# Hybrid layer: gated spatial mixing, recurrent matrix memory, convolutional feed-forward, final norm

A Trainium2 kernel in raw Bass, and a series of changes to it. Each change is traced through the code, then its result is given.

The kernel streams weight slots through two `raw` buffers. The scalar engine writes each slot's high part to `whi`, the vector engine writes the remainder to `wlo` (`whi_last` and `wlo_last` for the last slot; the gate slot's remainder goes to other columns of `whi[0]`), and the tensor engine multiplies both parts into two alternating `out_ps` tensors. The semaphores `w_loaded`, `w_hi`, `w_lo`, `done` and `evac` count slots and order load, split, matmul and evacuation. Many SBUF tensors are placed by hand at fixed offsets and share bytes in different phases, while `trp` and `aux` in PSUM hold transposes and column sums. At the end the last tile is handled in two column parts: squares are summed with ones-matmuls, a scale is formed, and the vector engine and GpSimd share the tiles of `y`, which are stored by DMA.

## The inputs

The reference program's inputs, by name, type and shape:

~~~text
x_prompt: float32 [1, 512, 1024]
x_sample: float32 [8, 1, 1024]
state_mlstm_C: float32 [1, 8, 4, 256, 128]
state_mlstm_n: float32 [1, 8, 4, 128]
state_mlstm_m: float32 [1, 8, 4]
state_ffn_conv: float32 [1, 8, 2, 5632]
w_in: float32 [1, 1024, 7176]
b_igate: float32 [1, 4]
b_fgate: float32 [1, 4]
g_norm1: float32 [1, 1024]
g_vnorm: float32 [1, 1024]
w_spatial: float32 [1, 4, 128, 128]
b_spatial: float32 [1, 4, 128]
w_branch_a: float32 [1, 1024, 1024]
w_branch_b: float32 [1, 1024, 1024]
w_out: float32 [1, 1024, 1024]
g_norm2: float32 [1, 1024]
w_up: float32 [1, 1024, 5632]
conv_w: float32 [1, 3, 5632]
conv_b: float32 [1, 5632]
w_down: float32 [1, 2816, 1024]
g_final: float32 [1024]
~~~

## The kernel

This version passes the check below. Parts that the changes do not touch are left out, as marked.

~~~python
from contextlib import ExitStack
import concourse.bass as bass
from concourse import mybir
F32 = mybir.dt.float32
F32R = mybir.dt.float32r
ALU = mybir.AluOpType
ACT = mybir.ActivationFunctionType
AX_X = mybir.AxisListType.X
P = 128
D_MODEL, SEQ, NB = 1024, 512, 8
NH, DK, DV = 4, 128, 256
NG, D_FF, CONV_W = 4, 2816, 3
EPS = 1e-6
TOK = SEQ + NB
HALF = TOK // 2
KT = D_MODEL // P
NC = SEQ // P
FT = D_FF // P
DVA = DV + 1
BIG = -3.0e38
S_FIRST = 0
S_GATE = 2
S_VB = 1
S_Q = S_VB + 8
S_U = S_Q + NH
S_K = S_U + 8
S_V = S_K + NH
S_O = S_V + 8
S_BY = S_O + 8
S_AY = S_BY + 16
S_WO = S_AY + 16
S_UP = S_WO + 8
S_DN = S_UP + 2 * FT
DN_CUTS = (0, 8, 15, 22)
N_SLOTS = S_DN + 3 * KT
PARTS = (slice(0, 280), slice(280, TOK))
Y_DVE = (5, 6)
CH = 120
XN_AT = ((), (), (), (), (0, 1), (2, 3), (4, 5), (6, 7))
WARM = 10
GW = 64
W_CUTS = (0, 2, 4, 8)
B_VB, B_SP, B_K, B_V, B_UNIT = 0, 8, 16, 20, 28
ROWB = 2 * NH * DK
ROW = ROWB + 4 * NH
class At:
    def __init__(self, c, i=None, s=0):
        self.c, self.i, self.s = c, i, s
    def __call__(self, extra=0):
        return self.c + extra if self.i is None else self.i * self.s + (self.c + extra)
    def half(self, extra=0):
        return self.c // 2 + extra if self.i is None else self.i * (self.s // 2) + (self.c // 2 + extra)
    def plus(self, k):
        return At(self.c + k, self.i, self.s)
def hybrid_layer(nc, ins, outs):
    with ExitStack() as ctx:
        base = nc.sbuf_base + 64 - nc.sbuf_base % 64
        ARENA = 190528
        fence = ctx.enter_context(nc.sbuf_tensor("arena", [P, (ARENA + 64) // 4], F32))
        assert fence is not None
        def at(name, shape, offset, dt=F32):
            return nc.alloc_sbuf_tensor_at(name, shape, dt, offset=base + offset)
        def sb(name, shape, dt=F32):
            return ctx.enter_context(nc.sbuf_tensor(name, shape, dt))
        def sem(name):
            return ctx.enter_context(nc.semaphore(name))
        XB = KT * TOK * 4
# ... lines 68 to 105 left out
        LAST = (DN_CUTS[3] - DN_CUTS[2]) * P
# ... lines 107 to 122 left out
        lf = at("lf", [NH, TOK], G0 + 4160)
        bcum = at("bcum", [NH, SEQ], G0 + 6240)
        mmax = at("mmax", [NH, SEQ], G0 + 8288)
        g3 = at("g3", [P, SEQ], G0 + 10336)
        lfe = at("lfe", [NH, TOK], G0 + 12384)
        nmm = at("nmm", [NH, SEQ], G0 + 14464)
        ghi = at("ghi", [32 + NH, TOK], G0 + 14464)
        glo = at("glo", [32 + NH, TOK], G0 + 12384)
        assert Q0 + 41152 <= 165952
        xres = at("xres", [P, KT, TOK], Q0)
        acth = at("acth", [P, FT, TOK], Q0, F32R)
        R0 = 165952
        raw = [at(f"raw{t}", [P, KT * P], R0 + 4096 * t) for t in range(2)]
        whi = [at(f"whi{t}", [P, KT * P], R0 + 8192 + 4096 * t, F32R) for t in range(2)]
        wlo = [at(f"wlo{t}", [P, KT * P], R0 + 16384 + 4096 * t, F32R) for t in range(2)]
        assert R0 + 24576 == ARENA
        ident = sb("ident", [P, P])
        ones = sb("ones", [P, P])
        maskmin = sb("maskmin", [P, P])
        sp_at = nc.sbuf_base + 64 - nc.sbuf_base % 64
        sp_place = sb("sp_place", [P, 4160 // 4])
        assert sp_place is not None
        row2 = nc.alloc_sbuf_tensor_at("row2", [P, ROWB], F32, offset=sp_at)
        ws = nc.alloc_sbuf_tensor_at("ws", [P, NG, P], F32, offset=sp_at)
        bs = nc.alloc_sbuf_tensor_at("bs", [P, NG, P], F32, offset=sp_at + 2048)
# ... lines 148 to 158 left out
        def st(name, shape, offset):
            return nc.alloc_sbuf_tensor_at(name, shape, F32, offset=stage_at + offset)
# ... lines 161 to 169 left out
        def spare(name, offset):
            return nc.alloc_sbuf_tensor_at(name, [P, P], F32, offset=sp_at + offset)
# ... lines 172 to 190 left out
        ssq = sb("ssq", [P, KT, NB])
        mixs = sb("mixs", [P, KT, NB])
        us = sb("us", [P, KT, NB])
        ks = sb("ks", [P, NH, NB])
        vs = sb("vs", [P, NB, KT])
        hs = sb("hs", [P, NB, KT])
        cq = sb("cq", [P, KT])
        srt = sb("srt", [NB, 12, NH])
        nd = sb("nd", [P, 2, 3])
        out_ps = [ctx.enter_context(nc.psum_tensor(f"out{t}", [P, 2, 512], F32)) for t in range(2)]
        trp = [ctx.enter_context(nc.psum_tensor(f"trp{t}", [P, NC, P], F32)) for t in range(2)]
        aux = ctx.enter_context(nc.psum_tensor("aux", [P, 2, 512], F32))
        def gate_cols(t, part=0):
            return t[:, :].rearrange("p (k m) -> p k m", k=KT)[:, :, part * GW:(part + 1) * GW]
        def vb_slot(j):
            return At(S_FIRST + j if j < 2 else S_VB + j)
        def piece(q):
            return slice(W_CUTS[q] * P, W_CUTS[q + 1] * P)
        scratch = nc.dram_tensor("scratch", (NB, ROW), F32).ap()
        maxima = nc.dram_tensor("maxima", (NH, SEQ), F32).ap()
        s_x = [sem(f"x_loaded{k}") for k in range(KT)]
        s_fw = [[sem(f"first_w{t}_loaded{q}") for q in range(2)] for t in range(2)]
        s_fh = sem("first_w_hi")
        s_fl = sem("first_w_lo")
        s_g = sem("gains_loaded")
# ... lines 216 to 304 left out
        s_x2f = sem("result_ready")
        s_sqf = sem("result_squared")
        s_xg = sem("results_gained")
        s_wh = sem("last_slot_hi")
        s_wl = sem("last_slot_lo")
        s_half = sem("last_halves_done")
        s_sqs = sem("first_half_squares_summed")
        s_accf = sem("final_sums")
        s_ssf = sem("final_broadcast")
        s_stdf = sem("final_std")
        s_rf = sem("final_scale")
        s_rp = sem("final_scale_in_psum")
        s_dg = sem("final_scale_diagonal")
        s_sp = sem("final_scale_spread")
        s_y = sem("y_dve")
        s_yp = sem("y_pool")
        s_out = sem("outputs_stored")
        s_yout = sem("y_stored")
        s_mp = sem("memory_prepared")
        def evacuated(eng, n):
            eng.wait_ge(evac[n.c % 2], n.half(2))
        block = ctx.enter_context(nc.Block())
        @block.sync
        def _(sp):
            def load(n, src, width=KT * P):
                p = n.c % 2
                if n.c >= 2:
                    sp.wait_ge(w_lo, n(-1))
                sp.dma_start(raw[p][:, 0:width], src).then_inc(w_loaded[p], 16)
            def load_slots(first, last):
                with sp.Fori(0, (last - first) // 2) as i:
                    for t in range(2):
                        n = At(first + t, i, 2)
                        load(n, wp[n()])
                if (last - first) % 2:
                    load(At(last - 1), wp[last - 1])
            wp = ins["w_slots"]
            def first_load(t, q):
                sp.dma_start(raw[t][:, piece(q)], wp[1 + t][:, piece(q)])\
                    .then_inc(s_fw[t][q] if q < 2 else w_loaded[t], 16)
            sp.dma_start(gains[:, :, :], ins["gains"]).then_inc(s_g, 16)
            for q, after in ((0, (1, 2)), (1, (3, 4)), (2, (5, 6, 7))):
                first_load(0, q)
                first_load(1, q)
                for k in after:
                    sp.dma_start(x0[:, k, :], ins["x_all"][:, k, :]).then_inc(s_x[k], 16)
            load(At(S_GATE), wp[0])
            load_slots(3, S_K)
            sp.wait_ge(s_xn, KT)
            for b in range(4):
                sp.dma_start(c_ring[:, b, :, :], ins["C_state"][b]).then_inc(s_cl[b], 16)
                load(At(S_K + b), wp[S_K + b])
            load_slots(S_V, S_O)
            sp.wait_ge(s_scr, 16)
            sp.dma_start(sc[:, :, :], scratch[:, ROWB:ROW].unsqueeze(0).broadcast_to([P, NB, 4 * NH])).then_inc(s_scal, 16)
            def load_row(b):
                sp.dma_start(rows[b % 4][:, :], scratch[b:b + 1, 0:ROWB].broadcast_to([P, ROWB])).then_inc(s_bc[b % 4], 16)
            for b in range(3):
                load_row(b)
                load(At(S_O + b), wp[S_O + b])
            sp.wait_ge(tr_done, B_UNIT)
            load_row(3)
            load(At(S_O + 3), wp[S_O + 3])
            for b in range(NB):
                t = b % 4
                sp.wait_ge(s_cn, b + 2)
                sp.dma_start(outs["C_sample"][b], c_ring[:, t, :, :]).then_inc(s_cs[t], 16)
                load(At(S_O + 4 + b), wp[S_O + 4 + b])
                if b + 4 < NB:
                    load_row(b + 4)
                    sp.wait_ge(s_cs[t], 16)
                    sp.dma_start(c_ring[:, t, :, :], ins["C_state"][b + 4]).then_inc(s_cl[t], 16)
            load_slots(S_O + 4 + NB, S_DN)
            with sp.Fori(0, KT // 2) as i:
                for s in range(6):
                    a, b = DN_CUTS[s % 3], DN_CUTS[s % 3 + 1]
                    load(At(S_DN + s, i, 6), ins["w_dn"][i * 2 + s // 3, :, a * P:b * P], (b - a) * P)
            def store_y(a, j0, j1):
                sp.dma_start(outs["y"][:, j0:j1, PARTS[a]], y[:, j0:j1, PARTS[a]]).then_inc(s_yout, 16)
            sp.wait_ge(s_y, Y_DVE[0])
            store_y(0, 0, Y_DVE[0])
            sp.wait_ge(s_yp, KT - Y_DVE[0])
            store_y(0, Y_DVE[0], KT)
            for j0, j1 in ((0, 2), (2, 4), (4, Y_DVE[1])):
                sp.wait_ge(s_y, Y_DVE[0] + j1)
                store_y(1, j0, j1)
            sp.wait_ge(s_yout, 16 * 7)
        @block.scalar
        def _(act):
            def A(out, in_, func=ACT.Copy, **kw_):
                return act.activation(out, in_, func, **kw_)
            def split(n, width=KT * P):
                p = n.c % 2
                act.wait_ge(w_loaded[p], n.half(1) * 16)
                if n.c >= 2:
                    act.wait_ge(done, n())
                A(whi[p][:, 0:width], raw[p][:, 0:width]).then_inc(w_hi, 1)
            def ready(n):
                act.wait_ge(done, n(2))
            def apart():
                act.wait_ge(done, 1)
            def both(t):
                return t.rearrange("p (a b) -> p a b", a=2)
            def out2(n):
                return out_ps[n.c % 2][:, :, 0:HALF]
            def smp(n):
                return out_ps[n.c % 2][:, 1, HALF - NB:HALF]
            def table_of_sqrt():
                A(unused[:, :], eps[:, :], ACT.Sqrt)
            act.dma_start(x0[:, 0, :], ins["x_all"][:, 0, :]).then_inc(s_x[0], 16)
            act.dma_start(gb[:, :], ins["gate_b"]).then_inc(s_const, 16)
            act.wait_ge(s_init, 1)
            table_of_sqrt()
            def first_hi(t, q):
                if q < 2:
                    act.wait_ge(s_fw[t][q], 16)
                else:
                    act.wait_ge(w_loaded[t], 16)
                A(whi[t][:, piece(q)], raw[t][:, piece(q)]).then_inc(s_fh if q < 2 else w_hi, 1)
            act.wait_ge(s_g, 16)
            for k in range(KT):
                act.wait_ge(s_x[k], 16)
                A(xuh[:, k, :], x0[:, k, :], scale=gains[:, 0, k:k + 1]).then_inc(s_xuh, 1)
                if k in (0, 2, 4):
                    first_hi(0, k // 2)
                    first_hi(1, k // 2)
            for k in range(KT):
                if k == 4:
                    act.wait_ge(w_loaded[0], 32)
                    act.wait_ge(done, At(S_GATE)())
                    A(gate_cols(whi[0]), gate_cols(raw[0])).then_inc(w_hi, 1)
                    A(both(ftmp[0][:, :]), out2(At(S_FIRST))).then_inc(evac[0], 1)
                A(xsq[:, k, :], x0[:, k, :], ACT.Square).then_inc(s_sq, 1)
            split(At(S_VB + 2))
            ready(At(S_FIRST + 1))
            A(both(ftmp[1][:, :]), out2(At(S_FIRST + 1))).then_inc(evac[1], 1)
            act.wait_ge(s_ss1, 1)
            act.wait_ge(s_init, 1)
            A(both(rbc1[:, :]), aux[:, :, 0:HALF], ACT.Sqrt, bias=eps[:, :], scale=1.0 / D_MODEL).then_inc(s_std, 1)
            ready(At(S_GATE))
            A(both(glo[:, :]), out_ps[0][GW:GW + 32 + NH, :, 0:HALF])
            A(both(ghi[:, :]), out_ps[0][0:32 + NH, :, 0:HALF]).then_inc(evac[0], 1)
            def normed_hi(k):
                act.wait_ge(s_xr, k + 1)
                A(xh[:, k, :], x0[:, k, :], scale=gains[:, 0, k:k + 1]).then_inc(s_xh, 1)
            def vb_gelu(j):
                if j < 2:
                    act.wait_ge(s_v0, j + 1)
                else:
                    evacuated(act, vb_slot(j))
                A(gvs[:, j, :], ftmp[j % 2][:, SEQ:TOK], ACT.Gelu_apprx_tanh)
                act.drain()
                A(ftmp[j % 2][:, :], ftmp[j % 2][:, :], ACT.Gelu_apprx_tanh).then_inc(s_vbg, 1)
            for j in range(2, 8):
                split(At(S_VB + j + 1))
                if j == 2:
                    vb_gelu(0)
                vb_gelu(j - 1)
                for k in XN_AT[j]:
                    normed_hi(k)
                if j == 4:
                    act.wait_ge(s_gr, 1)
                    act.wait_ge(s_const, 16)
                    A(lfe[:, :], fg[:, :], ACT.Abs, bias=gb[:, 1:2])
                    act.drain()
                    A(lfe[:, :], lfe[:, :], ACT.Exp, scale=-1.0)
                if j == 5:
                    act.drain()
                    A(lfe[:, :], lfe[:, :], ACT.Ln, bias=ones[0:NH, 0:1]).then_inc(s_ln, 1)
            split(At(S_VB + 9))
            vb_gelu(7)
            def q_step(j):
                n = At(S_Q + j)
                if j == 2:
                    act.wait_ge(s_vsr, 1)
                    A(rv[:, :], rv[:, :], ACT.Sqrt, bias=eps[:, :], scale=1.0 / D_MODEL).then_inc(s_rv, 1)
                split(n.plus(2))
                ready(n)
                A(both(qT[:, j, :]), out2(n)).then_inc(evac[n.c % 2], 1)
            for j in range(NH):
                q_step(j)
            def u_step(i, t, first=False):
                n = At(S_U + t, i, 2)
                j = i * 2 + t
                split(n.plus(2))
                apart()
                ready(n)
                if first:
                    act.wait_ge(tr_done, B_VB + 7 + t)
                else:
                    act.wait_ge(s_hbl, i * 2 + (t - 1))
                A(us[:, j, :], smp(n), ACT.Gelu_apprx_tanh)
                A(both(ftmp[t][:, :]), out2(n), ACT.Gelu_apprx_tanh).then_inc(evac[n.c % 2], 1)
                apart()
                act.wait_ge(s_hbp, i * 2 + (t + 1))
                A(hbh[:, j, 0:SEQ], ftmp[t][:, 0:SEQ]).then_inc(s_hbh, 1)
# ... lines 501 to 514 left out
            def k_side(h):
                act.wait_ge(s_darg, h + 1)
                A(d_exp[:, :], d_arg[:, :], ACT.Exp).then_inc(s_de, 1)
                for c in range(NC):
                    a = A(wq[:, c * P:(c + 1) * P], nmb[:, h, c * P:(c + 1) * P], ACT.Exp, bias=mpb[:, c, h:h + 1])
                a.then_inc(s_wq, 1)
                A(k_tok[:, :, h, :], trp[h % 2][:, :, :]).then_inc(tre[h % 2], 1)
            for h in range(NH):
                n = At(S_K + h)
# ... lines 524 to 533 left out
            def v_side(i, t):
                b = At(B_V + t, i, 2)
                apart()
                act.wait_ge(tr_done, b(1))
                A(v_tok[:, :, i, t * P:(t + 1) * P], trp[t][:, :, :]).then_inc(tre[t], 1)
# ... lines 539 to 634 left out
            def split_last():
                n = At(N_SLOTS - 1)
                act.wait_ge(w_loaded[n.c % 2], n.half(1) * 16)
                act.wait_ge(s_nc, 2 * FT)
                A(whi_last[:, :], raw[n.c % 2][:, 0:LAST]).then_inc(s_wh, 1)
            def dn_tile(i, t, last=False):
                for s in range(3):
                    n = At(S_DN + 3 * t + s, i, 6)
# ... lines 643 to 647 left out
            def dn_result(i, t):
                j = i * 2 + t
                apart()
                act.wait_ge(s_x2f, j + 1)
                act.wait_ge(s_accf, j + 1)
                A(sqa[:, :], x1[:, j, :], ACT.Square).then_inc(s_sqf, 1)
                A(xg[:, j, :], x1[:, j, :], scale=gains[:, 3, bass.ds(j, 1)])
            with act.Fori(0, KT // 2 - 1) as i:
# ... lines 656 to 661 left out
            def part_square(a):
                h = PARTS[a]
                act.wait_ge(s_x2f, KT + a)
                A(sqa[:, h], x1[:, KT - 1, h], ACT.Square).then_inc(s_sqf, 1)
            def part_gained(a):
                h = PARTS[a]
                A(xg[:, KT - 1, h], x1[:, KT - 1, h], scale=gains[:, 3, KT - 1:KT]).then_inc(s_xg, 1)
            def part_root(a):
                h = PARTS[a]
                act.wait_ge(s_ssf, a + 1)
                A(rbcf[:, h], aux[:, a, 0:h.stop - h.start], ACT.Sqrt, bias=eps[:, :], scale=1.0 / D_MODEL).then_inc(s_stdf, 1)
                act.wait_ge(s_rf, a + 1)
                A(aux[:, a, 0:h.stop - h.start], rbcf[:, h]).then_inc(s_rp, 1)
            part_square(0)
            part_gained(0)
            part_root(0)
            part_square(1)
            for c in range(2):
                act.wait_ge(s_ssf, 2 + c)
                A(nd[0:CH, 0, c:c + 1], trp[c][0:CH, 0, 0:1], ACT.Sqrt, bias=eps[0:CH, :], scale=1.0 / D_MODEL).then_inc(s_stdf, 1)
            part_gained(1)
            act.wait_ge(s_sp, 2)
            A(rbcf[:, PARTS[1]], out_ps[S_DN % 2][:, 0, 0:2 * CH]).then_inc(s_rf, 1)
            for j0, j1 in ((Y_DVE[1], KT - 1), (KT - 1, KT)):
                act.wait_ge(s_yp, KT - Y_DVE[0] + j1 - Y_DVE[1])
                act.dma_start(outs["y"][:, j0:j1, PARTS[1]], y[:, j0:j1, PARTS[1]]).then_inc(s_yout, 16)
        @block.vector
        def _(dve):
            TT, TS, STT = dve.tensor_tensor, dve.tensor_scalar, dve.scalar_tensor_tensor
            def low(n, width=KT * P):
                p = n.c % 2
                dve.wait_ge(w_hi, n(1))
                TT(wlo[p][:, 0:width], raw[p][:, 0:width], whi[p][:, 0:width].bitcast(F32), ALU.subtract)\
                    .then_inc(w_lo, 1)
            def ready(n):
                dve.wait_ge(done, n(2))
            def both(t):
                return t.rearrange("p (a b) -> p a b", a=2)
            def out2(n):
                return out_ps[n.c % 2][:, :, 0:HALF]
            dve.memset(eps[:, :], EPS).then_inc(done, 1)
            dve.memset(mrun[:, :], 0.0).then_inc(s_init, 1)
            dve.memset(ones[:, :], 1.0).then_inc(evac[0], 1)
            dve.memset(nd[:, :, :], 0.0).then_inc(evac[1], 1)
            dve.memset(srt[:, :, :], 0.0).then_inc(tre[0], 1)
            dve.memset(dm[:, :, :, :], 0.0).then_inc(tre[1], 1)
            dve.memset(state[:, :, :], 0.0).then_inc(s_st, 1)
            def first_low(t, q):
                if q < 2:
                    dve.wait_ge(s_fh, 2 * q + t + 1)
                else:
                    dve.wait_ge(w_hi, t + 1)
                TT(wlo[t][:, piece(q)], raw[t][:, piece(q)], whi[t][:, piece(q)].bitcast(F32), ALU.subtract)\
                    .then_inc(s_fl if q < 2 else w_lo, 1)
# ... lines 716 to 738 left out
            def normed_low(k):
                dve.wait_ge(s_xh, k + 1)
                STT(xl[:, k, :], x0[:, k, :], gains[:, 0, k:k + 1], xh[:, k, :].bitcast(F32),
                    ALU.mult, ALU.subtract).then_inc(s_xn, 1)
            def scaled_vb(j):
                n = vb_slot(j)
                ready(n)
                if j >= 2:
                    dve.wait_ge(tr_done, B_VB + j - 1)
                TT(both(ftmp[j % 2][:, :]), out2(n), both(rbc1[:, :]), ALU.mult).then_inc(evac[n.c % 2], 1)
            def first_scaled(t):
                evacuated(dve, At(S_FIRST + t))
                TT(ftmp[t][:, :], ftmp[t][:, :], rbc1[:, :], ALU.mult).then_inc(s_v0, 1)
            def gate_rows():
                evacuated(dve, At(S_GATE))
                TT(ghi[:, :], ghi[:, :], glo[:, :], ALU.add)
                dve.drain()
                for at0, rows_ in ((0, ig), (32, fg)):
                    o = TT(rows_[:, :], ghi[at0:at0 + NH, :], rbc1[at0:at0 + NH, :], ALU.mult)
                o.then_inc(s_gr, 1)
            def gate_cumsums():
                dve.wait_ge(s_const, 16)
                TS(ig[:, :], ig[:, :], gb[:, 0:1], None, ALU.add)
                dve.wait_ge(s_ln, 1)
                TS(lf[:, :], fg[:, :], gb[:, 1:2], 0.0, ALU.add, ALU.min)
                dve.drain()
                TT(lf[:, :], lf[:, :], lfe[:, :], ALU.subtract)
                dve.drain()
                for c in range(NC):
                    s = slice(c * P, (c + 1) * P)
                    dve.tensor_tensor_scan(bcum[:, s], ones[0:NH, :], lf[:, s], 0.0, ALU.mult, ALU.add)
            def gate_maxima():
                dve.wait_ge(s_mp, 1)
                dve.drain()
                TT(g3[0:NH, :], ig[:, 0:SEQ], bcum[:, :], ALU.subtract)
                for c in range(NC):
                    s, e = slice(c * P, (c + 1) * P), (c + 1) * P
                    dve.drain()
                    dve.tensor_tensor_scan(mmax[:, s], g3[0:NH, s], g3[0:NH, s], mrun[:, c:c + 1], ALU.max, ALU.max)
                    dve.drain()
                    TT(mrun[:, c + 1:c + 2], bcum[:, e - 1:e], mmax[:, e - 1:e], ALU.add)
                    TS(g3[32:32 + NH, s], g3[0:NH, s], mmax[:, e - 1:e], None, ALU.subtract)
            def gate_outputs():
                dve.wait_ge(s_tri, 1)
                dve.drain()
                STT(g3[64:64 + NH, :], bcum[:, :], -1.0, mmax[:, :], ALU.mult, ALU.subtract)
                TS(nmm[:, :], mmax[:, :], -1.0, None, ALU.mult).then_inc(s_nmm, 1)
                last = mmax[:, :].rearrange("h (c t) -> h c t", c=NC)[:, :, P - 1]
                dve.drain()
                TT(bcum[:, 0:NC], mrun[:, 0:NC], last, ALU.subtract)
                dve.drain()
                i4 = ident[0:NH, 0:NH].unsqueeze(1).broadcast_to([NH, NC, NH])
                TT(dm[:, 0, :, :], bcum[:, 0:NC].unsqueeze(2).broadcast_to([NH, NC, NH]), i4, ALU.mult)
                TT(dm[:, 1, :, :], mrun[:, 0:NC].unsqueeze(2).broadcast_to([NH, NC, NH]), i4, ALU.mult)\
                    .then_inc(s_grow, 1)
            def vb_side(j):
                dve.wait_ge(tr_done, B_VB + j + 1)
                dve.tensor_copy(g_tok[:, :, j * P:(j + 1) * P], trp[j % 2][:, :, :]).then_inc(tre[j % 2], 1)
            def vb_step(j):
                scaled_vb(j - 1)
                if j == 3:
                    vb_side(0)
                low(At(S_VB + j + 1))
                if j == 3:
                    vb_side(1)
                    gate_rows()
                if j == 4:
                    vb_side(2)
                for k in XN_AT[j]:
                    normed_low(k)
                if j >= 4:
                    vb_side(j - 1)
            first_scaled(0)
            low(At(S_VB + 3))
            first_scaled(1)
            for j in range(3, 8):
                vb_step(j)
            scaled_vb(7)
            low(At(S_VB + 9))
            vb_side(7)
            dve.wait_ge(s_vbg, KT)
            TT(ssq[:, :, :], gvs[:, :, :], gvs[:, :, :], ALU.mult)
            dve.drain()
            dve.tensor_reduce(cq[:, :], ssq[:, :, :].rearrange("p f b -> p b f"), AX_X, ALU.add).then_inc(s_ssm, 1)
            low(At(S_Q + 2))
            gate_cumsums()
            low(At(S_Q + 3))
            gate_maxima()
            dve.wait_ge(s_vss, 1)
            dve.tensor_reduce(rv[:, 0:NC], acct[:, :, :], AX_X, ALU.add)
            dve.wait_ge(s_ssk, 1)
            dve.tensor_copy(rv[:, NC:NC + NB], aux[:, 1, 80:88]).then_inc(s_vsr, 1)
            dve.wait_ge(s_rv, 1)
            dve.reciprocal(rv[:, :], rv[:, :])
            low(At(S_Q + 4))
            gate_outputs()
            low(At(S_Q + 5))
            dve.wait_ge(s_cp, 48)
            dve.drain()
            def v_stage(i, t):
                cols = bass.ds(i * 2 * P + t * P, P) if not isinstance(i, int) else slice((i * 2 + t) * P, (i * 2 + t + 1) * P)
                for c in range(NC):
                    o = STT(vst[t][:, c, :], g_tok[:, c, cols], rv[:, c:c + 1], gvrow[:, cols], ALU.mult, ALU.mult)
                o.then_inc(s_vst, 1)
            def u_step(i, t, last=False):
                n = At(S_U + t, i, 2)
                j = i * 2 + t
                low(n.plus(2))
                b = At(B_SP + t, i, 2)
                dve.wait_ge(tr_done, b(1))
                TT(trp[t][:, :, :], trp[t][:, :, :],
                   bs[:, i, :].unsqueeze(1).broadcast_to([P, NC, P]), ALU.add)
                dve.drain()
                evacuated(dve, n)
                TT(ftmp[t][:, 0:SEQ], ftmp[t][:, 0:SEQ], trp[t][:, :, :].rearrange("p c t -> p (c t)"), ALU.mult)\
                    .then_inc(s_hbp, 1)
                if not last:
                    v_stage(i + t, 1 - t)
                dve.wait_ge(s_hbh, j + 1)
                TT(hbl[:, j, 0:SEQ], ftmp[t][:, 0:SEQ], hbh[:, j, 0:SEQ].bitcast(F32), ALU.subtract).then_inc(s_hbl, 1)
                dve.nop().then_inc(tre[t], 1)
# ... lines 860 to 898 left out
            R = lambda r: srt[:, r, :]
# ... lines 900 to 1025 left out
            def hidden_low(i):
                dve.wait_ge(s_ah, i + 1)
                TT(actl[:, i, :], silu[:, :], acth[:, i, :].bitcast(F32), ALU.subtract).then_inc(s_al, 1)
# ... lines 1029 to 1064 left out
            def low_last():
                dve.wait_ge(s_wh, 1)
                TT(wlo_last[:, :], raw[(N_SLOTS - 1) % 2][:, 0:LAST], whi_last[:, :].bitcast(F32), ALU.subtract)\
                    .then_inc(s_wl, 1)
            def dn_tile(i, t, last=False):
                for s in range(3):
                    w = (3 * t + s + 2) % 3
# ... lines 1072 to 1074 left out
                j = i * 2 + t
                dve.wait_ge(done, At(S_DN + 3 * t + 2, i, 6)(2))
                bank = (S_DN + t) % 2
                o = out_ps[bank][:, :, 0:HALF]
                TT(both(x1[:, j, :]), o, both(x1[:, j, :]), ALU.add).then_inc(evac[bank], 1)
                dve.drain()
                dve.nop().then_inc(s_x2f, 1)
                dve.wait_ge(s_sqf, j + 1)
                TT(acc[:, :], acc[:, :], sqa[:, :], ALU.add).then_inc(s_accf, 1)
                dve.drain()
            dve.memset(acc[:, :], 0.0).then_inc(s_accf, 1)
            with dve.Fori(0, KT // 2 - 1) as i:
                for t in range(2):
                    dn_tile(i, t)
            dn_tile(3, 0, last=True)
            def part_result(a):
                h = PARTS[a]
                dve.wait_ge(s_half, a + 1)
                TT(x1[:, KT - 1, h], out_ps[(S_DN + 1) % 2][:, a, 0:h.stop - h.start], x1[:, KT - 1, h], ALU.add)\
                    .then_inc(s_x2f, 1)
            def part_scale(a):
                h = PARTS[a]
                dve.wait_ge(s_stdf, a + 1)
                dve.reciprocal(rbcf[:, h], rbcf[:, h]).then_inc(s_rf, 1)
                dve.wait_ge(s_xg, 1)
                dve.wait_ge(s_rp, a + 1)
            def part_y(a):
                h = PARTS[a]
                for j in range(Y_DVE[a]):
                    TT(y[:, j, h], xg[:, j, h], aux[:, a, 0:h.stop - h.start], ALU.mult).then_inc(s_y, 1)
            part_result(0)
            dve.wait_ge(s_sqf, KT)
            TT(sqa[:, PARTS[0]], sqa[:, PARTS[0]], acc[:, PARTS[0]], ALU.add).then_inc(s_sqs, 1)
            part_scale(0)
            part_y(0)
            part_result(1)
            for c in range(2):
                dve.wait_ge(s_stdf, 2 + c)
                dve.reciprocal(nd[0:CH, 1, c:c + 1], nd[0:CH, 0, c:c + 1])
                dve.drain()
                TS(sds[c][0:CH, 0:CH], ident[0:CH, 0:CH], nd[0:CH, 1, c:c + 1], None, ALU.mult).then_inc(s_dg, 1)
            dve.wait_ge(s_sp, 1)
            part_y(1)
        @block.gpsimd
        def _(pool):
            pool.memset(ident[:, :], 0.0)
            pool.memset(maskmin[:, :], 0.0)
            pool.drain()
            pool.affine_select(out=ident[:, :], in_=ident[:, :], compare_op=ALU.not_equal, fill=1.0, base=0,
                               pattern=[[-1, P]], channel_multiplier=1)
            pool.affine_select(out=maskmin[:, :], in_=maskmin[:, :], compare_op=ALU.is_ge, fill=BIG, base=0,
                               pattern=[[1, P]], channel_multiplier=-1).then_inc(s_tri, 1)
            pool.memset(g3[:, :], 0.0)
            pool.wait_ge(s_xu, KT)
# ... lines 1129 to 1133 left out
            pool.dma_start(ws[:, :, :], ins["w_sT"]).then_inc(s_ws, 16)
            pool.dma_start(gvrow[:, :], ins["g_vrow"].broadcast_to([P, D_MODEL])).then_inc(s_cp, 16)
            pool.dma_start(bs[:, :, :].rearrange("p g t -> p (g t)"), ins["b_s"].broadcast_to([P, NG * P])).then_inc(s_cp, 16)
            pool.dma_start(w00[:, :], ins["w_s00"].broadcast_to([P, NG])).then_inc(s_cp, 16)
# ... lines 1138 to 1140 left out
            def squares(jt, t):
                pool.wait_ge(tre[t], jt.half(2))
                g = g_tok[:, :, bass.ds(jt() * P, P)]
                pool.tensor_tensor(sqt[:, :, :], g, g, ALU.mult)
                pool.drain()
                pool.tensor_tensor(acct[:, :, :], acct[:, :, :], sqt[:, :, :], ALU.add)
                pool.drain()
# ... lines 1148 to 1186 left out
            pool.wait_ge(s_cn, NB)
            def stage_unit(c, t, first=False):
                if not (first and t < 2):
                    pool.wait_ge(s_unit, c * 4 + (t - 1))
# ... lines 1191 to 1221 left out
                pool.drain()
                pool.tensor_tensor(acc[:, :], acc[:, :], sqa[:, :], ALU.add)
                pool.drain()
            pool.nop().then_inc(s_acc, 1)
            with pool.Fori(0, FT) as i:
                for t in range(2):
                    pool.wait_ge(s_up, i * 2 + (t + 1))
                    pool.tensor_copy(nconv[:, i * 2 + t, :], up[t][:, SEQ:2 + TOK]).then_inc(s_nc, 1)
            pool.wait_ge(s_nc, 2 * FT)
            pool.dma_start(outs["conv_new"], nconv[:, :, :]).then_inc(s_out, 16)
            for a, h in enumerate(PARTS):
                pool.wait_ge(s_rf, a + 1)
                for j in range(Y_DVE[a], KT):
                    pool.wait_ge(s_xg, 1 if j < KT - 1 else a + 2)
                    pool.tensor_tensor(y[:, j, h], xg[:, j, h], rbcf[:, h], ALU.mult).then_inc(s_yp, 1)
            for t in range(4):
                pool.wait_ge(s_cs[t], 32)
            pool.wait_ge(s_out, 16 * 6)
        @block.tensor
        def _(pe):
            def MM(*a, **k):
                return pe.matmul(*a, **k)
            def tile(n, hi, lo, k0=0, nk=KT, bank=None, use=None, start=True, stop=True, mid=None, mid_at=3, each=None, end=None):
                p = n.c % 2
                pe.wait_ge(w_lo, n(1))
                if start:
                    pe.wait_ge(evac[p if bank is None else bank], n.half(1) if use is None else use)
                o = out_ps[p if bank is None else bank]
                for k in range(nk):
# ... lines 1251 to 1261 left out
                if end is not None:
                    end()
            def transposes(b, evn, vb=None):
                if vb is None:
                    evacuated(pe, evn)
# ... lines 1267 to 1272 left out
            def square_sums():
                pe.wait_ge(s_sum, 1)
                for a in range(2):
                    m = MM(aux[:, a, 0:HALF], ones[:, :], xsum[:, a * HALF:(a + 1) * HALF], start=True, stop=True)
                m.then_inc(s_ss1, 1)
            def vb_transposes(j):
                transposes(At(B_VB + j), None, vb=j)
            pe.wait_ge(evac[0], 1)
            for _ in range(WARM):
                MM(aux[:, 0, 0:P], ones[:, :], ones[:, :], start=True, stop=True)
            def first_pair():
                def part(t, k, wt, x):
                    for a in range(2):
                        m = MM(out_ps[t][:, a, 0:HALF], wt[:, k * P:(k + 1) * P], x[:, k, a * HALF:(a + 1) * HALF],
                               start=k == 0 and wt is whi[t] and x is xuh, stop=k == KT - 1 and wt is wlo[t])
                    return m
                def piece_ready(t, k, first, rest):
                    if k in (0, 2):
                        pe.wait_ge(first, k + t + 1)
                    if k == 4:
                        pe.wait_ge(rest, t + 1)
# ... lines 1294 to 1331 left out
            def v_sums():
                pe.wait_ge(s_ssm, 1)
                MM(aux[:, 1, 80:88], ones[:, :], cq[:, :], start=True, stop=True).then_inc(s_ssk, 1)
# ... lines 1335 to 1371 left out
            def sample_rows():
                pe.wait_ge(s_auxu, NH)
                for h in range(NH):
                    pe.transpose(aux[0:NB, 0, h * P:(h + 1) * P], ks[:, h, :], ident[:, :])
                    m = pe.transpose(aux[0:NB, 1, h * P:(h + 1) * P], qT[:, h, SEQ:TOK], ident[:, :])
                m.then_inc(s_rowd, 1)
# ... lines 1378 to 1398 left out
            def unit_transposes(c, t):
                b = At(B_UNIT + t, c, 4)
                pe.wait_ge(tre[t % 2], b.half(2))
                for a in range(2):
                    m = pe.transpose(aux[:, 1, a * P:(a + 1) * P], hn[t % 2][:, a * P:(a + 1) * P], ident[:, :])
                m.then_inc(s_ht, 1)
            pe.wait_ge(s_hbl, 9)
            def by_tile(c, t, first=False):
                xs = (xh, xl) if t % 2 == 0 else (hbh, hbl)
                tile(At(S_BY + t, c, 4), *xs, mid_at=1, mid=lambda: unit_products(c, t, first),
                     end=lambda: unit_transposes(c, t))
# ... lines 1410 to 1423 left out
            def norm_sums(ready, count, signal):
                pe.wait_ge(ready, count)
                for a in range(2):
                    m = MM(aux[:, a, 0:HALF], ones[:, :], acc[:, a * HALF:(a + 1) * HALF], start=True, stop=True)
                m.then_inc(signal, 1)
            tile(At(S_UP), x2h, x2l, each=s_x2, mid_at=5, mid=lambda: norm_sums(s_acc, 1, s_ss2))
            tile(At(S_UP + 1), x2h, x2l)
            with pe.Fori(1, FT) as i:
                for t in range(2):
                    tile(At(S_UP + t, i, 2), x2h, x2l)
            def dn_pair(i, first=False, count=6):
                for s in range(count):
                    t, q = s // 3, s % 3
                    bank = (S_DN + t) % 2
                    n = At(S_DN + s, i, 6)
                    if first and s < 3:
                        pe.wait_ge(s_al, FT - 1 if q < 2 else FT)
                    tile(n, acth, actl, k0=DN_CUTS[q], nk=DN_CUTS[q + 1] - DN_CUTS[q], bank=bank,
                         use=At(S_DN + t, i, 2).half(1), start=q == 0, stop=q == 2)
            def first_sums():
                pe.wait_ge(s_sqs, 1)
                MM(aux[:, 0, PARTS[0]], ones[:, :], sqa[:, PARTS[0]], start=True, stop=True).then_inc(s_ssf, 1)
            def last_tile():
                c = N_SLOTS - 3
                bank = (S_DN + 1) % 2
                pe.wait_ge(evac[bank], At(S_DN + 1, 3, 2).half(1))
                for a, h in enumerate(PARTS):
                    for q in range(3):
                        if a == 0 and q < 2:
                            pe.wait_ge(w_lo, c + q + 1)
                        if a == 0 and q == 2:
                            pe.wait_ge(s_wl, 1)
                        hi, lo = (whi[(c + q) % 2], wlo[(c + q) % 2]) if q < 2 else (whi_last, wlo_last)
                        for k in range(DN_CUTS[q], DN_CUTS[q + 1]):
                            w = slice((k - DN_CUTS[q]) * P, (k - DN_CUTS[q] + 1) * P)
                            o = out_ps[bank][:, a, 0:h.stop - h.start]
                            MM(o, hi[:, w], acth[:, k, h], start=k == 0, stop=False)
                            MM(o, hi[:, w], actl[:, k, h], start=False, stop=False)
                            m = MM(o, lo[:, w], acth[:, k, h], start=False, stop=k == FT - 1)
                            if a == 1 and k == 4:
                                first_sums()
                    m.then_inc(s_half, 1)
            dn_pair(0, True)
            with pe.Fori(1, KT // 2 - 1) as i:
                dn_pair(i)
            dn_pair(3, count=3)
            last_tile()
            pe.wait_ge(s_accf, KT)
            def chunk(c):
                return slice(PARTS[1].start + c * CH, PARTS[1].start + (c + 1) * CH)
            for c in range(2):
                MM(trp[c][0:CH, 0, 0:1], acc[:, chunk(c)], ones[:, 0:1], start=True, stop=False)
            pe.wait_ge(s_sqf, KT + 1)
            for c in range(2):
                MM(trp[c][0:CH, 0, 0:1], sqa[:, chunk(c)], ones[:, 0:1], start=False, stop=True).then_inc(s_ssf, 1)
            for spread in (aux[:, 1, 0:2 * CH], out_ps[S_DN % 2][:, 0, 0:2 * CH]):
                for c in range(2):
                    pe.wait_ge(s_dg, c + 1)
                    m = MM(spread[:, c * CH:(c + 1) * CH], ones[0:CH, :], sds[c][0:CH, 0:CH], start=True, stop=True)
                m.then_inc(s_sp, 1)
_OUTS = {
    "y": (P, KT, TOK), "state": (P, NH, DVA), "m_prompt": (NH, 1), "conv_new": (P, 2 * FT, 2 + NB),
    "conv_old": (P, 2 * FT, NB), "C_sample": (NB, P, KT, DK), "n_sample": (NB, NH * DK), "m_sample": (NB, NH),
    "v_sample": (P, KT, NB),
}
def kernel(**inputs):
    import numpy as np
    import concourse.bacc as bacc
    from concourse.bass_utils import run_bass_kernel_spmd as run
    a = {k: np.asarray(v) for k, v in inputs.items()}
    w_in = a["w_in"][0]
    def slot(w, c):
        return w[:, c:c + P].reshape(KT, P, P).transpose(1, 0, 2).reshape(P, KT * P)
# ... lines 1497 to 1530 left out
    for name, v in arrays.items():
        v = np.ascontiguousarray(v)
        feed[f"in_{name}"] = v
        ins[name] = nc.dram_tensor(f"in_{name}", v.shape, mybir.dt.from_np(v.dtype), kind="ExternalInput").ap()
    for name, shape in _OUTS.items():
        outs[name] = nc.dram_tensor(f"out_{name}", shape, F32, kind="ExternalOutput").ap()
# ... lines 1537 to 1553 left out
~~~

## The check

Each version is built for the chip and then run in the instruction-level simulator with its race detector on. The run must end, and the outputs must be finite and agree with the reference within bounds. A version can fail by a data race (a PSUM bank conflict among them), a semaphore race, a deadlock, NaN or inf, wrong values, a read of memory that it has not written, or a refusal by the build. The simulator fills memory that was never written with NaN and refuses most reads of bytes that still belong to an earlier tile.

## Change 1, to the kernel above

~~~diff
--- before.py
+++ after.py
@@ -34,7 +34,7 @@
 DN_CUTS = (0, 8, 15, 22)
 N_SLOTS = S_DN + 3 * KT
 PARTS = (slice(0, 280), slice(280, TOK))
-Y_DVE = (5, 6)
+Y_DVE = 5
 CH = 120
 XN_AT = ((), (), (), (), (0, 1), (2, 3), (4, 5), (6, 7))
 WARM = 10
@@ -381,12 +381,12 @@
                     load(At(S_DN + s, i, 6), ins["w_dn"][i * 2 + s // 3, :, a * P:b * P], (b - a) * P)
             def store_y(a, j0, j1):
                 sp.dma_start(outs["y"][:, j0:j1, PARTS[a]], y[:, j0:j1, PARTS[a]]).then_inc(s_yout, 16)
-            sp.wait_ge(s_y, Y_DVE[0])
-            store_y(0, 0, Y_DVE[0])
-            sp.wait_ge(s_yp, KT - Y_DVE[0])
-            store_y(0, Y_DVE[0], KT)
-            for j0, j1 in ((0, 2), (2, 4), (4, Y_DVE[1])):
-                sp.wait_ge(s_y, Y_DVE[0] + j1)
+            sp.wait_ge(s_y, Y_DVE)
+            store_y(0, 0, Y_DVE)
+            sp.wait_ge(s_yp, KT - Y_DVE)
+            store_y(0, Y_DVE, KT)
+            for count, j0, j1 in ((2, 0, 2), (4, 2, 4), (Y_DVE, 4, Y_DVE)):
+                sp.wait_ge(s_y, Y_DVE + count)
                 store_y(1, j0, j1)
             sp.wait_ge(s_yout, 16 * 7)
         @block.scalar
@@ -680,10 +680,10 @@
                 act.wait_ge(s_ssf, 2 + c)
                 A(nd[0:CH, 0, c:c + 1], trp[c][0:CH, 0, 0:1], ACT.Sqrt, bias=eps[0:CH, :], scale=1.0 / D_MODEL).then_inc(s_stdf, 1)
             part_gained(1)
-            act.wait_ge(s_sp, 2)
-            A(rbcf[:, PARTS[1]], out_ps[S_DN % 2][:, 0, 0:2 * CH]).then_inc(s_rf, 1)
-            for j0, j1 in ((Y_DVE[1], KT - 1), (KT - 1, KT)):
-                act.wait_ge(s_yp, KT - Y_DVE[0] + j1 - Y_DVE[1])
+            act.wait_ge(s_sp, 1)
+            A(rbcf[:, PARTS[1]], aux[:, 1, 0:2 * CH]).then_inc(s_rf, 1)
+            for count, j0, j1 in ((KT - Y_DVE - 1, Y_DVE, KT - 1), (KT - Y_DVE, KT - 1, KT)):
+                act.wait_ge(s_yp, KT - Y_DVE + count)
                 act.dma_start(outs["y"][:, j0:j1, PARTS[1]], y[:, j0:j1, PARTS[1]]).then_inc(s_yout, 16)
         @block.vector
         def _(dve):
@@ -1100,7 +1100,7 @@
                 dve.wait_ge(s_rp, a + 1)
             def part_y(a):
                 h = PARTS[a]
-                for j in range(Y_DVE[a]):
+                for j in range(Y_DVE):
                     TT(y[:, j, h], xg[:, j, h], aux[:, a, 0:h.stop - h.start], ALU.mult).then_inc(s_y, 1)
             part_result(0)
             dve.wait_ge(s_sqf, KT)
@@ -1231,7 +1231,7 @@
             pool.dma_start(outs["conv_new"], nconv[:, :, :]).then_inc(s_out, 16)
             for a, h in enumerate(PARTS):
                 pool.wait_ge(s_rf, a + 1)
-                for j in range(Y_DVE[a], KT):
+                for j in range(Y_DVE, KT):
                     pool.wait_ge(s_xg, 1 if j < KT - 1 else a + 2)
                     pool.tensor_tensor(y[:, j, h], xg[:, j, h], rbcf[:, h], ALU.mult).then_inc(s_yp, 1)
             for t in range(4):
@@ -1476,11 +1476,10 @@
             pe.wait_ge(s_sqf, KT + 1)
             for c in range(2):
                 MM(trp[c][0:CH, 0, 0:1], sqa[:, chunk(c)], ones[:, 0:1], start=False, stop=True).then_inc(s_ssf, 1)
-            for spread in (aux[:, 1, 0:2 * CH], out_ps[S_DN % 2][:, 0, 0:2 * CH]):
-                for c in range(2):
-                    pe.wait_ge(s_dg, c + 1)
-                    m = MM(spread[:, c * CH:(c + 1) * CH], ones[0:CH, :], sds[c][0:CH, 0:CH], start=True, stop=True)
-                m.then_inc(s_sp, 1)
+            for c in range(2):
+                pe.wait_ge(s_dg, c + 1)
+                m = MM(aux[:, 1, c * CH:(c + 1) * CH], ones[0:CH, :], sds[c][0:CH, 0:CH], start=True, stop=True)
+            m.then_inc(s_sp, 1)
 _OUTS = {
     "y": (P, KT, TOK), "state": (P, NH, DVA), "m_prompt": (NH, 1), "conv_new": (P, 2 * FT, 2 + NB),
     "conv_old": (P, 2 * FT, NB), "C_sample": (NB, P, KT, DK), "n_sample": (NB, NH * DK), "m_sample": (NB, NH),
~~~

The change gives the vector engine five tiles of `y` in both parts, drops the second spread into `out_ps[S_DN % 2]`, and makes the scalar engine fill `rbcf[:, PARTS[1]]` from `aux[:, 1, 0:2 * CH]` after `s_sp` reaches 1. Two things are to be checked: whether the scalar copy and `part_y(1)` never access that `aux` bank together, and whether the `s_y` and `s_yp` counts cover the tiles each store reads.

The tensor engine now writes `aux[:, 1, c * CH:(c + 1) * CH]` for `c` 0 and 1, and the second matmul raises `s_sp` to 1. `aux` is `[P, 2, 512]` in F32, so index 1 is one 2 KiB bank. `dve.wait_ge(s_sp, 1)` opens `part_y(1)`, whose five `TT` calls each read 240 columns of that bank. `act.wait_ge(s_sp, 1)` opens `A(rbcf[:, PARTS[1]], aux[:, 1, 0:2 * CH])`.

One increment therefore releases both readers. Through `s_sp` the scalar engine knows of vector work only up to the two `s_dg` instructions, and `part_y(1)` does not wait for the copy's `s_rf`. Both read all 128 partitions of one bank, unordered. The Trainium skill's PSUM page counts read against read by two engines in one bank and quadrant as a collision.

The store counts hold. `s_y` gains 5 per part, and the part 1 stores wait for 7, 9 and 10. `s_yp` gains 3 per part, and its waits are 3, 5 and 6. The bank race decides.

Verdict: it fails with a data race.

Result: the version failed with a data race.

~~~text
PsumBankConflict: PSUM bank conflict (core 0): Activation READ(aux) and the earlier DVE READ(aux) both use PSUM bank 7, partitions 0-31, and nothing orders them: the earlier instruction is DVE instruction #819 and engine Activation is only synchronized with DVE instructions through #814. Two engines may not access one 2048-byte PSUM bank within the same 32-partition quadrant at the same time, reads included and whether or not their bytes overlap (here partitions 0-127 on DVE and 0-127 on Activation): the bank is one single-ported RAM per partition and the hardware does not arbitrate. On trn2 the NEFF runs to completion and NRT reports TRAINIUM_NC_ERROR_TYPE_PSUM_COLLISION (NRT_EXEC_COMPLETED_WITH_ERR, code 1004), a colliding read can return corrupted data and a colliding Activation or DVE write is mostly dropped; measured for every pairing of a PE write, an Activation read or write and a DVE read or write in one block, clean across quadrants and across banks. Order the two with a semaphore wait, or put them on different banks. (neuron-cc's scheduler fences such pairs, in a pass concourse does not run; Tile serializes the accesses to each PSUM bank.)
[cut]
~~~

## Change 2, to the kernel above

~~~diff
--- before.py
+++ after.py
@@ -34,8 +34,7 @@
 DN_CUTS = (0, 8, 15, 22)
 N_SLOTS = S_DN + 3 * KT
 PARTS = (slice(0, 280), slice(280, TOK))
-Y_DVE = (5, 6)
-CH = 120
+Y_DVE = 5
 XN_AT = ((), (), (), (), (0, 1), (2, 3), (4, 5), (6, 7))
 WARM = 10
 GW = 64
@@ -314,8 +313,6 @@
         s_stdf = sem("final_std")
         s_rf = sem("final_scale")
         s_rp = sem("final_scale_in_psum")
-        s_dg = sem("final_scale_diagonal")
-        s_sp = sem("final_scale_spread")
         s_y = sem("y_dve")
         s_yp = sem("y_pool")
         s_out = sem("outputs_stored")
@@ -381,12 +378,12 @@
                     load(At(S_DN + s, i, 6), ins["w_dn"][i * 2 + s // 3, :, a * P:b * P], (b - a) * P)
             def store_y(a, j0, j1):
                 sp.dma_start(outs["y"][:, j0:j1, PARTS[a]], y[:, j0:j1, PARTS[a]]).then_inc(s_yout, 16)
-            sp.wait_ge(s_y, Y_DVE[0])
-            store_y(0, 0, Y_DVE[0])
-            sp.wait_ge(s_yp, KT - Y_DVE[0])
-            store_y(0, Y_DVE[0], KT)
-            for j0, j1 in ((0, 2), (2, 4), (4, Y_DVE[1])):
-                sp.wait_ge(s_y, Y_DVE[0] + j1)
+            sp.wait_ge(s_y, Y_DVE)
+            store_y(0, 0, Y_DVE)
+            sp.wait_ge(s_yp, KT - Y_DVE)
+            store_y(0, Y_DVE, KT)
+            for count, j0, j1 in ((2, 0, 2), (4, 2, 4), (Y_DVE, 4, Y_DVE)):
+                sp.wait_ge(s_y, Y_DVE + count)
                 store_y(1, j0, j1)
             sp.wait_ge(s_yout, 16 * 7)
         @block.scalar
@@ -676,14 +673,10 @@
             part_gained(0)
             part_root(0)
             part_square(1)
-            for c in range(2):
-                act.wait_ge(s_ssf, 2 + c)
-                A(nd[0:CH, 0, c:c + 1], trp[c][0:CH, 0, 0:1], ACT.Sqrt, bias=eps[0:CH, :], scale=1.0 / D_MODEL).then_inc(s_stdf, 1)
             part_gained(1)
-            act.wait_ge(s_sp, 2)
-            A(rbcf[:, PARTS[1]], out_ps[S_DN % 2][:, 0, 0:2 * CH]).then_inc(s_rf, 1)
-            for j0, j1 in ((Y_DVE[1], KT - 1), (KT - 1, KT)):
-                act.wait_ge(s_yp, KT - Y_DVE[0] + j1 - Y_DVE[1])
+            part_root(1)
+            for count, j0, j1 in ((KT - Y_DVE - 1, Y_DVE, KT - 1), (KT - Y_DVE, KT - 1, KT)):
+                act.wait_ge(s_yp, KT - Y_DVE + count)
                 act.dma_start(outs["y"][:, j0:j1, PARTS[1]], y[:, j0:j1, PARTS[1]]).then_inc(s_yout, 16)
         @block.vector
         def _(dve):
@@ -1100,7 +1093,7 @@
                 dve.wait_ge(s_rp, a + 1)
             def part_y(a):
                 h = PARTS[a]
-                for j in range(Y_DVE[a]):
+                for j in range(Y_DVE):
                     TT(y[:, j, h], xg[:, j, h], aux[:, a, 0:h.stop - h.start], ALU.mult).then_inc(s_y, 1)
             part_result(0)
             dve.wait_ge(s_sqf, KT)
@@ -1108,12 +1101,7 @@
             part_scale(0)
             part_y(0)
             part_result(1)
-            for c in range(2):
-                dve.wait_ge(s_stdf, 2 + c)
-                dve.reciprocal(nd[0:CH, 1, c:c + 1], nd[0:CH, 0, c:c + 1])
-                dve.drain()
-                TS(sds[c][0:CH, 0:CH], ident[0:CH, 0:CH], nd[0:CH, 1, c:c + 1], None, ALU.mult).then_inc(s_dg, 1)
-            dve.wait_ge(s_sp, 1)
+            part_scale(1)
             part_y(1)
         @block.gpsimd
         def _(pool):
@@ -1231,7 +1219,7 @@
             pool.dma_start(outs["conv_new"], nconv[:, :, :]).then_inc(s_out, 16)
             for a, h in enumerate(PARTS):
                 pool.wait_ge(s_rf, a + 1)
-                for j in range(Y_DVE[a], KT):
+                for j in range(Y_DVE, KT):
                     pool.wait_ge(s_xg, 1 if j < KT - 1 else a + 2)
                     pool.tensor_tensor(y[:, j, h], xg[:, j, h], rbcf[:, h], ALU.mult).then_inc(s_yp, 1)
             for t in range(4):
@@ -1469,18 +1457,10 @@
             dn_pair(3, count=3)
             last_tile()
             pe.wait_ge(s_accf, KT)
-            def chunk(c):
-                return slice(PARTS[1].start + c * CH, PARTS[1].start + (c + 1) * CH)
-            for c in range(2):
-                MM(trp[c][0:CH, 0, 0:1], acc[:, chunk(c)], ones[:, 0:1], start=True, stop=False)
+            late = aux[:, 1, 0:TOK - PARTS[1].start]
+            MM(late, ones[:, :], acc[:, PARTS[1]], start=True, stop=False)
             pe.wait_ge(s_sqf, KT + 1)
-            for c in range(2):
-                MM(trp[c][0:CH, 0, 0:1], sqa[:, chunk(c)], ones[:, 0:1], start=False, stop=True).then_inc(s_ssf, 1)
-            for spread in (aux[:, 1, 0:2 * CH], out_ps[S_DN % 2][:, 0, 0:2 * CH]):
-                for c in range(2):
-                    pe.wait_ge(s_dg, c + 1)
-                    m = MM(spread[:, c * CH:(c + 1) * CH], ones[0:CH, :], sds[c][0:CH, 0:CH], start=True, stop=True)
-                m.then_inc(s_sp, 1)
+            MM(late, ones[:, :], sqa[:, PARTS[1]], start=False, stop=True).then_inc(s_ssf, 1)
 _OUTS = {
     "y": (P, KT, TOK), "state": (P, NH, DVA), "m_prompt": (NH, 1), "conv_new": (P, 2 * FT, 2 + NB),
     "conv_old": (P, 2 * FT, NB), "C_sample": (NB, P, KT, DK), "n_sample": (NB, NH * DK), "m_sample": (NB, NH),
~~~

The change computes the second part's scale as the first part's, with two ones-matmuls into `late` and `part_root(1)`/`part_scale(1)`, and sets `Y_DVE` to 5. Two things are to be checked: whether `s_ssf`, `s_stdf`, `s_rf` and `s_rp` order every access to `aux` bank 1 and `rbcf[:, PARTS[1]]`, and whether the two matmuls add complete `acc` and `sqa` columns in one accumulation group.

`first_sums` raises `s_ssf` to 1 and the closing matmul into `late` raises it to 2. `part_root(1)` waits for 2, reads `aux[:, 1, 0:240]` into `rbcf[:, PARTS[1]]` and raises `s_stdf` to 2. `part_scale(1)` waits for that, inverts in place and raises `s_rf` to 2. The scalar engine waits for `s_rf` 2 before copying into the bank and raising `s_rp` to 2, which `part_scale(1)` awaits before `part_y(1)` reads it. GpSimd also waits for `s_rf` 2 and only reads `rbcf`. Each of these accesses follows its predecessor by a count.

`s_accf` reaches `KT` = 8 by one memset and seven `dn_tile` additions, so `acc` is complete. `pe.wait_ge(s_sqf, KT + 1)` then covers `part_square(1)`. The vector engine's addition into `sqa` touches only `PARTS[0]`, leaving columns 280 to 519 whole.

The first matmul has `start=True`, the second `start=False`, with none between them and 240 columns in one bank. By the Trainium skill's PSUM page the first overwrites and the second adds.

Verdict: it passes the check.

Result: the version passed the check.

## Change 3, to the kernel above

~~~diff
--- before.py
+++ after.py
@@ -462,25 +462,26 @@
                 vb_gelu(j - 1)
                 for k in XN_AT[j]:
                     normed_hi(k)
-                if j == 4:
-                    act.wait_ge(s_gr, 1)
-                    act.wait_ge(s_const, 16)
-                    A(lfe[:, :], fg[:, :], ACT.Abs, bias=gb[:, 1:2])
-                    act.drain()
-                    A(lfe[:, :], lfe[:, :], ACT.Exp, scale=-1.0)
-                if j == 5:
-                    act.drain()
-                    A(lfe[:, :], lfe[:, :], ACT.Ln, bias=ones[0:NH, 0:1]).then_inc(s_ln, 1)
             split(At(S_VB + 9))
             vb_gelu(7)
+            def softplus():
+                act.wait_ge(s_gr, 1)
+                act.wait_ge(s_const, 16)
+                A(lfe[:, :], fg[:, :], ACT.Abs, bias=gb[:, 1:2])
+                act.drain()
+                A(lfe[:, :], lfe[:, :], ACT.Exp, scale=-1.0)
+                act.drain()
+                A(lfe[:, :], lfe[:, :], ACT.Ln, bias=ones[0:NH, 0:1]).then_inc(s_ln, 1)
             def q_step(j):
                 n = At(S_Q + j)
+                split(n.plus(2))
+                ready(n)
+                A(both(qT[:, j, :]), out2(n)).then_inc(evac[n.c % 2], 1)
+                if j == 0:
+                    softplus()
                 if j == 2:
                     act.wait_ge(s_vsr, 1)
                     A(rv[:, :], rv[:, :], ACT.Sqrt, bias=eps[:, :], scale=1.0 / D_MODEL).then_inc(s_rv, 1)
-                split(n.plus(2))
-                ready(n)
-                A(both(qT[:, j, :]), out2(n)).then_inc(evac[n.c % 2], 1)
             for j in range(NH):
                 q_step(j)
             def u_step(i, t, first=False):
~~~

The change moves the scalar engine's Abs, Exp and Ln on `lfe` into `softplus()`, called in `q_step(0)`, and moves the `rv` square root behind the copy to `qT` in `q_step(2)`. Two things are to be checked: whether the waits on `s_ln`, `s_vsr` and `s_rv` form no cycle with `split`, `low` and `done`, and whether `fg` and `lfe` stay intact from `gate_rows` until `gate_cumsums` has read them.

In `q_step(0)`, `split` of slot 11 and `ready` of slot 9 both wait for `done` 11, and `softplus()` follows. On the vector engine `low(At(S_Q + 2))` stands before the `s_ln` wait, and it already needs that split's `w_hi` 12. Tile 9 thus finishes before `gate_cumsums` in either order, and `s_gr` was raised in `vb_step(3)`.

In `q_step(2)`, `split` of slot 13 and `ready` of slot 11 wait for `done` 13. The load of slot 13 needs `w_lo` 12, given by slot 11's `low`. After `s_rv` the vector engine only inverts `rv` before `low(At(S_Q + 4))`, which itself needs slot 13's split. Tile 11 therefore cannot depend on work behind `s_rv`. Slot 12's split precedes the `s_vsr` wait, so no circle closes.

`gate_rows` writes `fg` and raises `s_gr`; Abs and `gate_cumsums` only read it. `lfe` shares bytes with `glo`, whose last reader drains before `s_gr`. Drains separate Abs, Exp and Ln, and `s_ln` precedes the subtraction of `lfe`, so both stay intact.

Verdict: it passes the check.

Result: the version passed the check.
